# A change to a kernel

A Trainium2 kernel in raw Bass. Each change is traced through the code before it is run; then its result is given, and at the end why.

## The inputs

From the reference program:

~~~python
D_MODEL = 1024
BATCH = 1
SEQ = 256
DEPTH = 2
HEAD_DIM = 64
BRANCH_WIDTH = 256
N_BRANCH = 4
SB_HEADS = 4
Q_BLOCK = 128
S5_GROUPS = 16
S5_GROUP_CH = 16
S5_STATE = 64
S5_WIDTH = S5_GROUPS * S5_GROUP_CH
GLA_HEADS = 4
GLA_DK = 32
GLA_DV = 64
GLA_GATE_RANK = 16
GLA_GATE_NORM = 16.0
GLA_CHUNK = 64
DSA_HEADS = 4
DSA_PATTERNS = ((128, 1), (512, 4), (2048, 16))
DSA_BLOCK = 128
ROPE_THETA = 10000.0
D_FF = 2816
RMS_EPS = 1e-6
IN_SPLITS = (
    3 * SB_HEADS * HEAD_DIM,
    S5_WIDTH,
    GLA_HEADS * GLA_DK,
    GLA_HEADS * GLA_DK,
    GLA_HEADS * GLA_DV,
    GLA_HEADS * GLA_DV,
    GLA_GATE_RANK,
    3 * DSA_HEADS * HEAD_DIM,
    N_BRANCH * D_MODEL,
)
IN_WIDTH = sum(IN_SPLITS)
kernel_name = "hybrid_gated_four_mixer_macaron"
~~~

The reference program's inputs, by name, type and shape:

~~~text
x: float32 [1, 256, 1024]
ffn1_norm: float32 [2, 1024]
ffn1_w_in: float32 [2, 1024, 5632]
ffn1_w_out: float32 [2, 2816, 1024]
mix_norm: float32 [2, 1024]
w_in: float32 [2, 1024, 6672]
s5_lam_re: float32 [2, 16, 64]
s5_lam_im: float32 [2, 16, 64]
s5_log_step: float32 [2, 16]
s5_b_re: float32 [2, 16, 64, 16]
s5_b_im: float32 [2, 16, 64, 16]
s5_c_re: float32 [2, 16, 16, 64]
s5_c_im: float32 [2, 16, 16, 64]
s5_d: float32 [2, 16, 16]
s5_w_glu: float32 [2, 256, 512]
gla_w_gate: float32 [2, 16, 128]
gla_b_gate: float32 [2, 128]
gla_norm: float32 [2, 256]
dsa_q_norm: float32 [2, 64]
dsa_k_norm: float32 [2, 64]
w_branch: float32 [2, 4, 256, 1024]
w_out: float32 [2, 1024, 1024]
ffn2_norm: float32 [2, 1024]
ffn2_w_in: float32 [2, 1024, 5632]
ffn2_w_out: float32 [2, 2816, 1024]
~~~

## The kernel

This version passes the check below. Parts that the changes do not touch are left out, as marked.

~~~python
import math
from contextlib import ExitStack
import numpy as np
import concourse.bass as bass
from concourse import mybir
F32 = mybir.dt.float32
F32R = mybir.dt.float32r
ACT = mybir.ActivationFunctionType
ALU = mybir.AluOpType
AX = mybir.AxisListType
P = 128
LAYERS = 2
T = 256
D = 1024
KT = D // P
DFF = 2816
FT = DFF // P
BW = 256
HEADS = 4
EPS = 1e-6
BLK = 2048
HALF = BLK // 2
QUARTER = BLK // 4
RING = 3
# ... lines 25 to 32 left out
PER_LAYER = 2 * FFN_BLOCKS + MIX_BLOCKS
assert PER_LAYER % RING == 0 and FFN_BLOCKS % RING == 0 and MIX_BLOCKS % RING == 0
NATURAL = {"dq", "dk", "sbv", "dv", "gv"}
SLOT = {name: m for m, name in enumerate(SEQ)}
# ... lines 37 to 42 left out
BY_ACT = [SEQ[m] in NATURAL for m in range(NSEQ)]
NTH = [sum(BY_ACT[i] == BY_ACT[m] and not is_branch(i) for i in range(m + 1)) for m in range(NSEQ)]
EVACUATED = [m for m in range(NSEQ) if not is_branch(m)]
TANH_OF = [1 + max(GATES.index((q, n)) for n in range(4)) for q in range(4)]
def bank_of(m):
# ... lines 48 to 54 stand in the diff
ATT = T + P
GC = 32
NGC = T // GC
GLA_MOST = math.exp(85.0)
STATES = 1024
# ... lines 60 to 71 left out
for _name, _n in [("g_ffn1", KT), ("g_mix", KT), ("g_ffn2", KT), ("gla_norm", 2), ("b_gate", 1),
# ... lines 73 to 79 left out
class PER:
    w_hi = 2 * PER_LAYER
    w_lo = 2 * PER_LAYER
# ... lines 83 to 91 left out
    res = 12
# ... lines 93 to 101 left out
    u_hi = 12
    u_lo = 12
# ... lines 104 to 178 left out
class Steps:
    def __init__(self, eng, sem, layer, per):
        self.eng, self.sem, self.layer, self.per, self.n = eng, sem, layer, per, 0
    def mark(self, ins):
        ins.then_inc(self.sem, 1)
# ... lines 184 to 187 left out
    def link(self, ins):
        self.wait(self.mark(ins))
def build(nc, x_in, stream, params_in, const_in, out):
    ctx = ExitStack()
    with ctx:
        def sb(name, shape, dt=F32):
            return ctx.enter_context(nc.sbuf_tensor(name, shape, dt))
        def sem(name):
            return ctx.enter_context(nc.semaphore(name))
        raw = sb("raw", [P, RING, BLK])
        w_hi = sb("w_hi_t", [P, RING, BLK], F32R)
        w_lo = sb("w_lo_t", [P, RING, BLK], F32R)
        hT = sb("hT", [P, KT, T])
# ... lines 201 to 232 left out
        u_hi, u_lo = u_t[:, 0, :, :], u_t[:, 1, :, :]
# ... lines 234 to 239 left out
        mix_hi = [(h_hi if dt < 2 else u_hi)[:, dt, :] for dt in range(KT)]
        mix_lo = [(h_lo if dt < 2 else u_lo)[:, dt, :] for dt in range(KT)]
# ... lines 242 to 254 left out
        banks = ctx.enter_context(nc.psum_tensor("banks", [P, 8, 512], F32))
        landed = [sem(f"landed{i}") for i in range(RING)]
        s = Signals()
        s.w_hi = sem("w_hi")
        s.w_lo = sem("w_lo")
# ... lines 260 to 268 left out
        s.res = sem("res")
# ... lines 270 to 272 left out
        s.ss = sem("ss")
        s.v = sem("v")
        s.y0 = sem("y0")
        s.rstd = sem("rstd")
        s.row = sem("row")
# ... lines 278 to 285 stand in the diff
        s.tanh = sem("tanh")
        s.s5_exp = sem("s5_exp")
        s.s5_red = sem("s5_red")
        s.s5_trig = sem("s5_trig")
        s.s5_tab = sem("s5_tab")
# ... lines 291 to 342 left out
        s.pb_half = sem("pb_half")
        s.gated = sem("gated")
        s.mixed = sem("mixed")
        s.m_hi = sem("m_hi")
        s.m_lo = sem("m_lo")
# ... lines 348 to 357 stand in the diff
        s_out = sem("out_stored")
        def c(name, rows=P):
            a, n = CONST[name]
            return cst[0:rows, a:a + n]
        def p_(name):
            a, n = PARAM[name]
            return prm[:, a:a + n]
        eps_c, half_pi_c, one_c = (c("scalars")[:, i:i + 1] for i in range(3))
        block = ctx.enter_context(nc.Block())
        @block.sync
# ... lines 368 to 386 stand in the diff
            load(RING + 2, 2)
            sp.dma_start(cst[:, NFIRST:NCONST], const_in[:, NFIRST:NCONST]).then_inc(s_rest, 16)
            for layer in range(LAYERS):
                def next_three(n0):
                    for slot in range(RING):
                        sp.wait_ge(s.w_lo, layer * PER.w_lo + 2 * n0 + 2 * slot + 2)
                        load(layer * PER_LAYER + n0 + slot, slot)
                with sp.Fori(1 if layer == 0 else 0, (FFN_BLOCKS + MIX_BLOCKS) // RING) as t:
                    next_three(t * RING + RING)
                rest = PER_LAYER // RING
                if layer + 1 < LAYERS:
                    sp.wait_ge(s.u_lo, layer * PER.u_lo + 12)
                    sp.dma_start(prm[:, :], params_in[layer + 1]).then_inc(s_params, 16)
                else:
                    rest -= 1
                with sp.Fori((FFN_BLOCKS + MIX_BLOCKS) // RING, rest) as t:
                    next_three(t * RING + RING)
            for q in range(4):
                sp.wait_ge(s.res, (LAYERS - 1) * PER.res + 4 + 8 + q + 1)
                sp.dma_start(out[:, 2 * q:2 * q + 2, :], hT[:, 2 * q:2 * q + 2, :]).then_inc(s_out, 16)
            sp.wait_ge(s_out, 4 * 16)
            sp.wait_ge(s_params, LAYERS * 16)
        @block.tensor
        def _(pe):
            pe.sem_inc(s.w_used, RING)
            def three(o, st, mv, start, stop, inc=None):
                pe.matmul(o, st[0], mv[0], start=start, stop=False, skip_group_check=True)
                pe.matmul(o, st[0], mv[1], start=False, stop=False, skip_group_check=True)
                ins = pe.matmul(o, st[1], mv[0], start=False, stop=stop, skip_group_check=True)
                if inc is not None:
                    ins.then_inc(inc, 1)
            def w(slot, a, n):
                return w_hi[:, slot, a:a + n], w_lo[:, slot, a:a + n]
            def act_tiles(kt, a=0, n=T, where=0):
                return in_hi[where][:, kt, a:a + n], in_lo[where][:, kt, a:a + n]
# ... lines 422 to 428 stand in the diff
                    pe.wait_ge(s.w_lo, layer * PER.w_lo + 2 * b + 8)
                def in_part(b, slot, bank, where, kts, tiles=2):
                    for kt in kts:
                        for ct in range(tiles):
                            last = kt == KT - 1 and ct == tiles - 1
                            three(banks[:, bank, ct * T:(ct + 1) * T], w(slot, kt * 256 + ct * P, P),
                                  act_tiles(kt, where=where), kt == 0 and ct == 0, last, s.w_used if last else None)
                def in_block(b, slot, bank, where=0, tiles=2):
                    block_ready(b)
                    in_part(b, slot, bank, where, range(KT), tiles)
                def wide_block(b, slot, bank, where):
                    block_ready(b)
                    for kt in range(KT):
                        for ct in range(2):
                            st = w(slot, kt * 256 + ct * P, P)
                            pe.matmul(banks[:, bank + ct, :], st[0], in_t[where][:, :, kt, :],
                                      start=kt == 0, stop=False, skip_group_check=True)
                            ins = pe.matmul(banks[:, bank + ct, 0:T], st[1], in_hi[where][:, kt, :],
                                            start=False, stop=kt == KT - 1, skip_group_check=True)
                    ins.then_inc(s.w_used, 1)
                def first_two(b, bank, norm, where):
                    for n, (j, q) in enumerate(STRAIGHT):
                        if q == 0:
                            block_ready(b + j)
                        pe.wait_ge(s.u_lo, layer * PER.u_lo + 4 * norm + q + 1)
                        in_part(b + j, (b + j) % 3, bank + j, where, (2 * q, 2 * q + 1))
                        if n == SS_AFTER:
# ... lines 456 to 470 stand in the diff
                        for tt in range(2):
                            last = kt == KT - 1 and tt == 1
                            three(banks[:, bank, tt * BW:(tt + 1) * BW], act_tiles(kt, tt * P, P),
                                  w(slot, kt * 256, 256), kt == 0 and tt == 0, last,
                                  s.w_used if last else None)
                def sum_squares(norm):
                    pe.wait_ge(s_const, 16)
                    pe.wait_ge(s.sq_sum, layer * PER.sq_sum + norm + 1)
                    pe.wait_ge(s.res, layer * PER.res + 4 * norm + 4)
                    for tt in range(2):
                        for k in range(2):
                            ins = single(banks[:, 7, tt:tt + 1], squares[0][:, k, tt * P:(tt + 1) * P],
                                         c("neg_ones")[:, 0:1], tt == 0 and k == 0, k == 1)
                    ins.then_inc(s.ss, 1)
                def rstd_to_row(norm):
                    pe.wait_ge(s.rstd, layer * PER.rstd + norm + 1)
                    for tt in range(2):
                        ins = single(banks[:, 7, T + tt * P:T + (tt + 1) * P], rstd[:, norm, tt:tt + 1].to_broadcast([P, P]),
                                     c("ident"), tt == 0, True)
                    ins.then_inc(s.row, 1)
                def ffn(f, b0):
                    def out_block(i, b, slot, tiles_first, hi=h_hi, lo=h_lo):
                        block_ready(b)
# ... lines 494 to 496 left out
                        for dt, k in order:
                            first = isinstance(i, int) and i == 0 and k == 0
                            o = banks[:, dt // 2, (dt % 2) * T:(dt % 2 + 1) * T]
                            last = (dt, k) == order[-1]
                            three(o, w(slot, k * D + dt * P, P), (hi[:, k, :], lo[:, k, :]),
# ... lines 502 to 512 stand in the diff
                    pe.wait_ge(s.row_read, layer * PER.row_read + 2 * f + 1)
                    in_block(b0 + 3, b0 % 3, 7, where=f)
                    out_block(0, b0 + 4, (b0 + 1) % 3, False)
                    with pe.Fori(2, FT // 2 - 1) as i:
                        pe.wait_ge(s.h_ab, layer * PER.h_ab + FT * f + 2 * i - 1)
# ... lines 518 to 527 left out
                def mixer():
# ... lines 529 to 534 left out
                    def attend(bank, v, att):
                        for h in range(HEADS):
                            o = banks[64 * (h % 2):64 * (h % 2) + 64, bank, (h // 2) * T:(h // 2 + 1) * T]
                            single(o, v[:, 0, 64 * h:64 * h + 64], att[:, h, 0:T], h < 2, False)
                            ins = single(o[:, P:T], v[:, 1, 64 * h:64 * h + 64], att[:, h, T:ATT], False, True)
                        return ins
                    def s5_in(pair):
# ... lines 542 to 547 left out
                        for part in range(2):
                            for i in (2 * pair, 2 * pair + 1):
                                q = 32 * (i % 4)
                                a = PARAM["s5_b"][0] + (part * 2 + i // 4) * P
                                ins = single(banks[:, 6 + i % 2, part * T:(part + 1) * T], prm[q:q + 32, a:a + P],
                                             s5u[q:q + 32, i // 4, :], part == 0, True)
                        ins.then_inc(s.s5_p, 1)
                    def s5_out(pair):
# ... lines 556 to 558 left out
                        for part in range(2):
                            for i in (2 * pair, 2 * pair + 1):
                                q = 32 * (i % 4)
                                o = banks[q:q + 32, 3, (i // 4) * T:(i // 4 + 1) * T]
                                ins = single(o, s5c[:, part, i, :], st[:, i % 2, part, :], part == 0 and i < 4, part == 1)
                        ins.then_inc(s.s5_y, 1)
# ... lines 565 to 569 left out
                    def sb_suffix(h):
                        pe.wait_ge(s.sb_sp, layer * PER.sb_sp + h + 1)
                        bank = 4 + h % 2
                        single(banks[:, bank, 0:T], c("neg_suffix"), attA[:, h, 0:T], False, False)
                        single(banks[:, bank, P:T], c("neg_ones"), attA[:, h, T:ATT], False, False)
                        single(banks[:, bank, T:ATT], c("neg_suffix"), attA[:, h, T:ATT], False, True) \
                            .then_inc(s.sb_acc, 1)
                    def gla_scores(part):
# ... lines 578 to 581 left out
                        for i in range(4 * part, 4 * part + 4):
                            at = P * i if i < 4 else P * 4 + T * (i - 4)
                            for jt in range(1 if i < 4 else 2):
                                col = GC * i if jt == 0 else T + GC * i - P
                                for h in range(HEADS):
                                    r = slice(32 * h, 32 * h + 32)
                                    ins = single(banks[:, 4 + h, col:col + GC], kd[r, at + jt * P:at + (jt + 1) * P],
                                                 gq[r, GC * i:GC * i + GC], i == 0, True)
                        if part == 1:
                            ins.then_inc(s.gla_att, 1)
# ... lines 592 to 599 left out
                    def dsa_turn(h):
# ... lines 601 to 605 left out
                        for j in range(3):
                            ins = pe.transpose(banks[:, 6 + h % 2, j * P:(j + 1) * P], attB[:, h, j * P:(j + 1) * P],
                                               c("ident"))
                        ins.then_inc(s.dsa_pt, 1)
                    def pieces(m):
# ... lines 611 to 616 left out
                        if m == 4:
                            pe.wait_ge(s.evac_v, layer * PER.evac_v + NTH[SLOT["gg"]])
                            single(banks[:, 2, 0:T], p_("w_gate")[0:16, :], gq[0:16, :]).then_inc(s.gla_z, 1)
# ... lines 620 to 638 left out
                        if m == 15:
# ... lines 640 to 643 left out
                            for side in range(2):
                                for pair in range(2):
                                    for tt in range(2):
                                        ins = pe.transpose(
# ... lines 648 to 650 left out
                            ins.then_inc(s.dsa_t, 1)
# ... lines 652 to 659 left out
                        if m == 21:
# ... lines 661 to 666 left out
                            for ct in range(4):
                                for k in range(2):
                                    a = PARAM["w_glu"][0] + k * 2 * BW + ct * P
                                    ins = single(banks[:, 4 + ct // 2, (ct % 2) * T:(ct % 2 + 1) * T],
                                                 prm[:, a:a + P], s5g[:, 2, k * T:(k + 1) * T], k == 0 and ct % 2 == 0, k == 1)
                            ins.then_inc(s.s5_glu, 1)
# ... lines 673 to 707 left out
                    def out_part(o, kts):
                        b, tiles = b0 + NSEQ + o, OUT_TILES[o]
                        for kt in kts:
                            pe.wait_ge(s.m_lo, layer * PER.m_lo + kt + 1)
                            for ct in range(len(tiles)):
                                last = kt == KT - 1 and ct == len(tiles) - 1
                                col = (tiles[ct] % 2) * T
                                three(banks[:, tiles[ct] // 2, col:col + T],
                                      w(b % 3, kt * P * len(tiles) + ct * P, P), (mix_hi[kt], mix_lo[kt]),
                                      kt == 0 and col == 0, last, s.w_used if last else None)
                    pe.wait_ge(s.evac_v, layer * PER.evac_v + PER.evac_v)
                    block_ready(b0 + NSEQ)
                    out_part(0, range(6))
                    block_ready(b0 + NSEQ + 1)
# ... lines 722 to 724 left out
                    for o in range(2, len(OUT_TILES)):
                        block_ready(b0 + NSEQ + o)
# ... lines 727 to 737 left out
        def _(act):
            def round_half(layer, k, slot, half):
                if half == 0:
                    act.wait_ge(landed[slot], (layer * (PER_LAYER // RING) + k + 1) * 16)
                    act.wait_ge(s.w_used, layer * PER_LAYER + k * RING + slot + 1)
                a = half * HALF
                act.activation(w_hi[:, slot, a:a + HALF], raw[:, slot, a:a + HALF], ACT.Copy) \
                    .then_inc(s.w_hi, 2 if one_tile(k, slot) else 1)
            def round_weights(layer, k, slot):
                round_half(layer, k, slot, 0)
                if not one_tile(k, slot):
                    round_half(layer, k, slot, 1)
            def split_pair(stage, name, q, where=0):
                act.wait_ge(s.res, 4 * stage + q + 1)
                for kt in (2 * q, 2 * q + 1):
                    ins = act.activation(in_hi[where][:, kt, :], hT[:, kt, :], ACT.Copy, scale=p_(name)[:, kt:kt + 1])
                ins.then_inc(s.u_hi, 1)
# ... lines 755 to 779 stand in the diff
                own = Steps(act, s.act, layer, PER.act)
                def second_half(f, j, buf, k, slot):
                    act.wait_ge(s.w_used, layer * PER.w_used + RING * k + slot + 1 + RING)
                    act.wait_ge(s.h_prod, layer * PER.h_prod + FT * f + j - 1)
                    act.activation(ab[:, buf, :, :], banks[:, 4 + 2 * buf:6 + 2 * buf, T:2 * T], ACT.Copy) \
# ... lines 785 to 788 left out
                def hidden_hi(f, j, buf, k=None, slot=None, hi=h_hi):
# ... lines 790 to 792 left out
                    act.activation(hi[:, buf, :], hf[:, buf, :], ACT.Copy).then_inc(s.h_hi, 1)
                def ffn(f):
# ... lines 795 to 799 left out
                    else:
                        hidden_hi(f, 0, 0)
                        round_weights(layer, k0 + 1, 0)
                        silu(f, 1, 1)
                    hidden_hi(f, 1, 1)
                    round_weights(layer, k0 + 1, 1)
                    silu(f, 2, 0)
                    round_weights(layer, k0 + 1, 2)
                    silu(f, 3, 1)
                    round_weights(layer, k0 + 2, 0)
                    hidden_hi(f, 2, 0, k0 + 1, 1)
                    hidden_hi(f, 3, 1)
                    round_weights(layer, k0 + 2, 1)
                    if f == 0:
                        act.wait_ge(s_params, (layer + 1) * 16)
                        act.activation(s5n[:, 0, :], p_("log_step"), ACT.Exp).then_inc(s.s5_exp, 1)
                    def body(i):
                        second_half(f, 2 * i, 0, k0 + i - 1, 2)
                        silu(f, 2 * i, 0)
                        round_weights(layer, k0 + i, 2)
                        hidden_hi(f, 2 * i, 0, k0 + i, 0)
                        round_weights(layer, k0 + i + 1, 0)
# ... lines 822 to 824 left out
                        round_weights(layer, k0 + i + 1, 1)
                    body(2)
                    if f == 0:
# ... lines 828 to 830 left out
                        act.activation(s5n[:, 8, :], s5n[:, 6, :], ACT.Sin, bias=half_pi_c, scale=-1.0) \
# ... lines 832 to 839 left out
                    round_weights(layer, k0 + i, 2)
# ... lines 841 to 846 left out
                    stage, name = layer * 3 + (1 if f == 0 else 3), "g_mix" if f == 0 else "g_ffn1"
                    round_weights(layer, k0 + i + 1, 0)
                    round_weights(layer, k0 + i + 1, 1)
                    if f == 1:
                        act.wait_ge(s_params, (layer + 2) * 16)
                    split_pair(stage, name, 0)
                    square_pair(stage, 0)
                    split_pair(stage, name, 1)
                    square_pair(stage, 1)
                    split_pair(stage, name, 2)
                    split_pair(stage, name, 3)
# ... lines 858 to 877 left out
                def evacuate(m):
                    bank = banks[:, bank_of(m), :]
# ... lines 880 to 882 left out
                    for tt in range(2):
# ... lines 884 to 888 left out
                        ins = act.activation(dst, bank[:, tt * BW:(tt + 1) * BW], ACT.Copy,
                                             scale=rstd[:, 1, tt:tt + 1])
                    ins.then_inc(s.evac_a, 1)
                def pieces(m):
# ... lines 893 to 904 left out
                    if m == 6:
                        act.wait_ge(s.gla_mid, layer * PER.gla_mid + 1)
                        for i in range(NGC):
# ... lines 908 to 910 left out
                            ins = act.activation(gq[:, GC * i:GC * i + GC], gB[:, 0, GC * i:GC * i + GC], ACT.Exp,
                                                 scale=1.0 / 16, bias=gmid[:, 1, i:i + 1])
                        ins.then_inc(s.gla_exp, 1)
# ... lines 914 to 916 left out
                    if m == 9:
                        act.wait_ge(s.dsa_ms, layer * PER.dsa_ms + 1)
                        own.link(act.activation(dms[:, 2, :], dms[:, 1, :], ACT.Ln))
                        act.activation(dms[:, 2, :], dms[:, 2, :], ACT.Exp, scale=-0.5).then_inc(s.dsa_y0, 1)
# ... lines 921 to 923 left out
                    if m == 14:
                        act.wait_ge(s.gla_o, layer * PER.gla_o + 1)
                        act.activation(gn[:, 0, :], banks[:, 2, :], ACT.Copy).then_inc(s.gla_oc, 1)
# ... lines 927 to 930 left out
                    if m == 15:
                        act.wait_ge(s.dsa_t, layer * PER.dsa_t + 1)
                        act.activation(dqT, banks[:, 6, :], ACT.Copy, scale=0.125).then_inc(s.dsa_qk, 1)
                        act.activation(dkT, banks[:, 7, :], ACT.Copy).then_inc(s.dsa_qk, 1)
# ... lines 935 to 940 left out
                    if m == 16:
                        act.wait_ge(s.gla_v, layer * PER.gla_v + 1)
                        own.link(act.activation(gn[:, 3, :], gn[:, 1, :], ACT.Ln))
                        act.activation(gn[:, 3, :], gn[:, 3, :], ACT.Exp, scale=-0.5).then_inc(s.gla_y0, 1)
                    if m in (19, 20):
                        for h in (2 * m - 38, 2 * m - 37):
                            act.wait_ge(s.dsa_pt, layer * PER.dsa_pt + h + 1)
                            act.activation(attB[:, h, :], banks[:, 6 + h % 2, 0:ATT], ACT.Copy) \
# ... lines 949 to 952 left out
                    if m == 21:
# ... lines 954 to 956 left out
                        act.activation(s5g[:, 1, :], banks[:, 5, :], ACT.Tanh, scale=0.25).then_inc(s.s5_sig, 1)
# ... lines 958 to 961 left out
                def mixed_hi(dt):
# ... lines 963 to 965 left out
                    act.activation(mix_hi[dt], U[:, dt, :], ACT.Copy, scale=0.5).then_inc(s.m_hi, 1)
                def mixer():
                    k0 = FFN_BLOCKS // RING
                    for m in range(NSEQ):
                        if BY_ACT[m]:
                            evacuate(m)
                        if is_branch(m):
# ... lines 973 to 975 left out
                            round_weights(layer, k0 + m // RING + 1, m % RING)
# ... lines 977 to 979 left out
                        round_weights(layer, k0 + m // RING + 1, m % RING)
# ... lines 981 to 986 left out
                    for o in range(len(OUT_TILES) - 1):
                        m = NSEQ + o
                        round_weights(layer, k0 + m // RING + 1, m % RING)
                        if o < 3:
                            split_pair(layer * 3 + 2, "g_ffn2", o, where=1)
                            square_pair(layer * 3 + 2, o)
                    split_pair(layer * 3 + 2, "g_ffn2", 3, where=1)
                    square_pair(layer * 3 + 2, 3)
                    round_weights(layer, (FFN_BLOCKS + MIX_BLOCKS) // RING, 2)
# ... lines 996 to 1000 left out
        def _(dve):
            dve.sem_inc(s.w_lo, 2 * RING)
            def half_rest(layer, k, slot, half):
                a = half * HALF
                dve.wait_ge(s.w_hi, layer * PER.w_hi + 2 * (k * RING + slot) + half + 1)
                dve.tensor_tensor(w_lo[:, slot, a:a + HALF], raw[:, slot, a:a + HALF],
                                  w_hi[:, slot, a:a + HALF].bitcast(F32), ALU.subtract) \
                    .then_inc(s.w_lo, 2 if one_tile(k, slot) else 1)
            def rest_of_weights(layer, k, slot):
                half_rest(layer, k, slot, 0)
                if not one_tile(k, slot):
                    half_rest(layer, k, slot, 1)
            def split_pair(stage, name, q, where=0):
                dve.wait_ge(s.u_hi, 4 * stage + q + 1)
                for kt in (2 * q, 2 * q + 1):
                    ins = dve.scalar_tensor_tensor(out=in_lo[where][:, kt, :], in0=hT[:, kt, :],
                                                   scalar=p_(name)[:, kt:kt + 1],
                                                   in1=in_hi[where][:, kt, :].bitcast(F32),
                                                   op0=ALU.mult, op1=ALU.subtract)
                ins.then_inc(s.u_lo, 1)
            def add_squares(done):
                for q in range(4):
                    dve.wait_ge(s.sq, 4 * done + q + 1)
                ins = dve.tensor_tensor(squares[0], squares[0], squares[1], ALU.add)
                ins.then_inc(s.sq_add, 1)
                dve.tensor_tensor(squares[2], squares[2], squares[3], ALU.add).then_inc(s.sq_add, 1)
# ... lines 1027 to 1054 stand in the diff
                own = Steps(dve, s.dve, layer, PER.dve)
                def newton(v, y, t, o):
                    own.link(dve.tensor_tensor(t, y, y, ALU.mult))
                    own.link(dve.tensor_tensor(t, t, v, ALU.mult))
                    own.link(dve.tensor_scalar(t, t, -0.5, 1.5, ALU.mult, ALU.add))
                    own.link(dve.tensor_tensor(o, y, t, ALU.mult))
# ... lines 1061 to 1072 left out
                def reduce_angles():
                    N = lambda i: s5n[:, i, :]
                    dve.wait_ge(s.s5_exp, layer * PER.s5_exp + 1)
                    dve.tensor_tensor(N(1), p_("lam_re"), N(0), ALU.mult)
                    own.link(dve.tensor_tensor(N(3), p_("lam_im"), N(0), ALU.mult))
# ... lines 1078 to 1085 left out
                    own.mark(dve.tensor_tensor(N(9), p_("lam_re"), p_("lam_re"), ALU.mult))
                    own.link(dve.tensor_tensor(N(10), p_("lam_im"), p_("lam_im"), ALU.mult))
                    own.link(dve.tensor_tensor(N(9), N(9), N(10), ALU.add))
                    dve.reciprocal(N(10), N(9)).then_inc(s.s5_rden, 1)
                def scale(f, j, buf, k, slot, bank=None):
# ... lines 1091 to 1093 left out
                    bank = 4 + buf if bank is None else bank
                    dve.tensor_tensor(ab[:, buf, :, :], banks[:, bank, :].rearrange("p (c t) -> p c t", c=2),
# ... lines 1096 to 1108 left out
                def hidden_lo(f, j, buf, hi=h_hi, lo=h_lo):
                    dve.wait_ge(s.h_hi, layer * PER.h_hi + FT * f + j + 1)
                    dve.tensor_tensor(lo[:, buf, :], hf[:, buf, :], hi[:, buf, :].bitcast(F32), ALU.subtract) \
                        .then_inc(s.h_lo, 1)
                def ffn(f):
                    k0 = ffn_steps(f)
                    scale(f, 0, 0, k0, 0)
                    if (layer, f) == (0, 0):
                        scale(f, 1, 1, k0, 1)
# ... lines 1118 to 1120 left out
                    else:
                        product(f, 0, 0)
                        hidden_lo(f, 0, 0)
                        rest_of_weights(layer, k0 + 1, 0)
                        scale(f, 1, 1, k0, 1)
                        product(f, 1, 1)
                    hidden_lo(f, 1, 1)
                    rest_of_weights(layer, k0 + 1, 1)
                    scale(f, 2, 0, k0, 2, 6)
                    product(f, 2, 0)
                    rest_of_weights(layer, k0 + 1, 2)
                    scale(f, 3, 1, k0 + 1, 0, 7)
# ... lines 1133 to 1159 left out
                    def residual(q):
# ... lines 1161 to 1164 left out
                        dve.scalar_tensor_tensor(out=hT[:, 2 * q:2 * q + 2, :].rearrange("p a t -> p (a t)"),
                                                 in0=banks[:, q, :], scalar=0.5,
                                                 in1=hT[:, 2 * q:2 * q + 2, :].rearrange("p a t -> p (a t)"),
                                                 op0=ALU.mult, op1=ALU.add).then_inc(s.res, 1)
                    def split(q):
                        dve.wait_ge(s.res, layer * PER.res + 4 + 8 * f + q + 1)
# ... lines 1171 to 1190 left out
                def s5_rotate(pair):
# ... lines 1192 to 1197 left out
                    bank = banks[:, 6:8, :].rearrange("p i (c t) -> p i c t", c=2)
                    wide = lambda x: x[:, i:i + 2, :].unsqueeze(2).to_broadcast([P, 2, 2, T])
                    dve.tensor_tensor(s5x[:, :, 0, :, :], bank, wide(rotC), ALU.mult)
                    dve.tensor_tensor(s5x[:, :, 1, :, :], bank, wide(rotS), ALU.mult).then_inc(s.s5_rot, 1)
# ... lines 1202 to 1204 left out
                    dve.tensor_tensor(im, im, s5x[:, :, 1, 0, :], ALU.subtract).then_inc(s.s5_x, 1)
                def s5_scan(pair):
                    dve.wait_ge(s.s5_x, layer * PER.s5_x + pair + 1)
                    for i in (2 * pair, 2 * pair + 1):
                        decay = s5n[:, 2, i:i + 1].to_broadcast([P, T])
                        for part in range(2):
                            ins = dve.tensor_tensor_scan(s5x[:, i % 2, 1, part, :], decay, s5x[:, i % 2, 0, part, :],
                                                         0.0, ALU.mult, ALU.add)
                    ins.then_inc(s.s5_scan, 1)
                def branch_lo(n, turn, y, scale):
                    dve.wait_ge(s.b_hi, layer * PER.b_hi + turn + 1)
                    dve.scalar_tensor_tensor(out=b_lo[:, n, :, :].rearrange("p a t -> p (a t)"), in0=y, scalar=scale,
                                             in1=b_hi[:, n, :, :].rearrange("p a t -> p (a t)").bitcast(F32),
                                             op0=ALU.mult, op1=ALU.subtract).then_inc(s.b_lo, 1)
# ... lines 1219 to 1240 left out
                def pieces(m):
# ... lines 1242 to 1349 left out
                    if m == 20:
# ... lines 1351 to 1355 left out
                        for k in range(2):
                            ins = dve.scalar_tensor_tensor(
                                out=yb[:, 1, k, :], in0=gn[:, 0, k * T:(k + 1) * T], scalar=p_("gla_norm")[:, k:k + 1],
                                in1=gn[:, 2, k * T:(k + 1) * T], op0=ALU.mult, op1=ALU.mult)
                        ins.then_inc(s.y, 1)
# ... lines 1361 to 1368 left out
                def gate(dt):
# ... lines 1370 to 1377 left out
                    bank = 4 + 2 * (dt % 2)
# ... lines 1379 to 1387 left out
                def evacuate(m):
                    dve.wait_ge(s.w_used, layer * PER.w_used + FFN_BLOCKS + m + 1 + RING)
                    bank, factor = banks[:, bank_of(m), :].rearrange("p (c t) -> p c t", c=2), 1.0
# ... lines 1391 to 1396 left out
                    elif SEQ[m] == "gg":
                        dst, bank, n = gq[:, :].unsqueeze(1), bank[:, 0:1, :], 1
# ... lines 1399 to 1404 left out
                def mixer():
# ... lines 1406 to 1428 left out
                    for o, tiles in enumerate(OUT_TILES):
                        m = NSEQ + o
                        q = tiles[0] // 2
                        if o != 3:
                            dve.wait_ge(s.w_used, layer * PER.w_used + RING * (k0 + m // RING) + m % RING + 1 + RING)
                            x = hT[:, 2 * q:2 * q + 2, :].rearrange("p a t -> p (a t)")
                            dve.tensor_tensor(x, banks[:, q, :], x, ALU.add).then_inc(s.res, 1)
                            dve.wait_ge(s.res, layer * PER.res + 8 + q + 1)
# ... lines 1437 to 1450 left out
        def _(pool):
# ... lines 1452 to 1638 left out
        put("g_ffn1", tiles(i["ffn1_norm"][layer]))
# ... lines 1640 to 1678 left out
~~~

## The check

Each version is built for the chip and then run in the instruction-level simulator with its race detector on. The run must end, and the outputs must be finite and agree with the reference within bounds. A version can fail by a data race, a semaphore race, a deadlock, NaN or inf, wrong values, a read of memory that it has not written, or a refusal by the build. The simulator fills memory that was never written with NaN and refuses most reads of bytes that still belong to an earlier tile.

## Change 1, to the kernel above

~~~diff
--- before.py
+++ after.py
@@ -48,7 +48,8 @@
     return EVACUATED.index(m) % 2
 STRAIGHT = [(j, q) for j in range(2) for q in range(4)]
 SS_AFTER, ROW_AFTER = 3, 5
-HALVES = [(j, q) for half in range(2) for j in range(2) for q in (2 * half, 2 * half + 1)]
+FIRST_U = [(0, 1), (1, 2), (2, 4), (4, 8)]
+FIRST_W = [(0, 0, 1), (0, 1, 2), (1, 0, 2), (2, 0, 2), (0, 2, 4), (1, 2, 4), (2, 2, 4)]
 S5_AT = (1, 5, 9, 13)
 LAST_OF_U = (3, 3)
 MIXED_AT = [((0,), (1,)), ((), ()), ((), ()), ((2, 3, 4, 5), (6, 7))]
@@ -278,8 +279,10 @@
         s.row_read = sem("row_read")
         s.u_hi = sem("u_hi")
         s.u_lo = sem("u_lo")
-        s.q_hi = sem("first_quarter_hi")
-        s.q_lo = sem("first_quarter_lo")
+        s.first_u_hi = sem("first_u_hi")
+        s.first_u_lo = sem("first_u_lo")
+        s.first_w_hi = sem("first_w_hi")
+        s.first_w_lo = sem("first_w_lo")
         s.warm = sem("warm")
         s.evac_v = sem("evac_v")
         s.evac_a = sem("evac_a")
@@ -348,10 +351,9 @@
         s.dve = sem("dve")
         s.act = sem("act")
         s.pool = sem("pool")
-        s_x = [sem(f"x_landed{q}") for q in range(3)]
+        s_x = [sem(f"x_landed{n}") for n in range(len(FIRST_U))]
         s_gain = sem("gains_landed")
-        s_first = [sem(f"first_quarter_landed{q}") for q in range(2)]
-        s_second = sem("second_half_landed")
+        s_first = [sem(f"first_piece_landed{n}") for n in range(len(FIRST_W))]
         s_const = sem("const_landed")
         s_rest = sem("rest_of_const_landed")
         s_params = sem("params_landed")
@@ -368,19 +370,25 @@
         def _(sp):
             def load(n, slot):
                 sp.dma_start(raw[:, slot, :], stream[n]).then_inc(landed[slot], 16)
+            def first_x(n):
+                a, b = FIRST_U[n]
+                sp.dma_start(hT[:, a:b, :], x_in[:, a:b, :]).then_inc(s_x[n], 16)
+            def first_weights(n):
+                slot, a, b = FIRST_W[n]
+                sp.dma_start(raw[:, slot, a * 256:b * 256], stream[slot][:, a * 256:b * 256]).then_inc(s_first[n], 16)
+            first_x(0)
             sp.dma_start(prm[:, 0:NGAIN], params_in[0][:, 0:NGAIN]).then_inc(s_gain, 16)
-            for q in range(2):
-                a = QUARTER * q
-                sp.dma_start(hT[:, 2 * q:2 * q + 2, :], x_in[:, 2 * q:2 * q + 2, :]).then_inc(s_x[q], 16)
-                sp.dma_start(raw[:, 0, a:a + QUARTER], stream[0][:, a:a + QUARTER]).then_inc(s_first[q], 16)
-            sp.dma_start(raw[:, 1, 0:HALF], stream[1][:, 0:HALF]).then_inc(s_second, 16)
-            sp.dma_start(hT[:, 4:8, :], x_in[:, 4:8, :]).then_inc(s_x[2], 16)
-            sp.dma_start(raw[:, 0, HALF:BLK], stream[0][:, HALF:BLK]).then_inc(landed[0], 16)
-            sp.dma_start(raw[:, 1, HALF:BLK], stream[1][:, HALF:BLK]).then_inc(landed[1], 16)
-            load(2, 2)
+            first_x(1)
+            first_weights(3)
+            first_x(2)
+            for n in (4, 5, 6):
+                first_weights(n)
+            first_x(3)
+            for slot in range(RING):
+                sp.dma_start(raw[:, slot, HALF:BLK], stream[slot][:, HALF:BLK]).then_inc(landed[slot], 16)
             sp.dma_start(cst[:, 0:NFIRST], const_in[:, 0:NFIRST]).then_inc(s_const, 16)
             for n in range(2):
-                sp.wait_ge(s.w_lo, 2 * RING + 3 + n)
+                sp.wait_ge(s.w_lo, 2 * RING + 2 + 2 * n)
                 load(RING + n, n)
             sp.dma_start(prm[:, NGAIN:NPARAM], params_in[0][:, NGAIN:NPARAM]).then_inc(s_params, 16)
             sp.wait_ge(s.w_lo, 2 * RING + 6)
@@ -422,7 +430,7 @@
             def single(o, st, mv, start=True, stop=True):
                 return pe.matmul(o, st, mv, start=start, stop=stop, skip_group_check=True)
             pe.wait_ge(s.warm, 1)
-            for _ in range(7):
+            for _ in range(6):
                 single(banks[:, 7, 0:T], attB[:, 0, 0:P], attB[:, 0, 0:T])
             for layer in range(LAYERS):
                 def block_ready(b):
@@ -456,15 +464,28 @@
                             sum_squares(norm)
                         if n == ROW_AFTER:
                             rstd_to_row(norm)
-                def very_first_two(bank):
-                    for n, (j, q) in enumerate(HALVES):
-                        if n == 0:
-                            pe.wait_ge(s.q_lo, 1)
+                def very_first_three(bank):
+                    for n, (j, a, b) in enumerate(FIRST_W):
+                        if a < 2:
+                            pe.wait_ge(s.first_u_lo, b)
                         else:
-                            pe.wait_ge(s.w_lo, 2 * RING + 1 + n // 2)
-                        pe.wait_ge(s.u_lo, q + 1)
-                        in_part(j, j, bank + j, 0, (2 * q, 2 * q + 1))
-                    sum_squares(0)
+                            pe.wait_ge(s.u_lo, 2)
+                        pe.wait_ge(s.first_w_lo, n + 1)
+                        in_part(j, j, bank + j, 0, range(a, b))
+                    for j in range(3):
+                        for q in (2, 3):
+                            pe.wait_ge(s.u_lo, q + 1)
+                            if q == 2:
+                                pe.wait_ge(s.first_w_lo, len(FIRST_W) + j + 1)
+                            else:
+                                pe.wait_ge(s.w_lo, 2 * RING + 2 * j + 2)
+                            if j < 2 or q == 2:
+                                in_part(j, j, bank + j, 0, (2 * q, 2 * q + 1))
+                        if j == 1:
+                            sum_squares(0)
+                    in_part(2, 2, bank + 2, 0, (6,))
+                    rstd_to_row(0)
+                    in_part(2, 2, bank + 2, 0, (7,))
                 def natural_block(b, slot, bank):
                     block_ready(b)
                     for kt in range(KT):
@@ -502,11 +523,7 @@
                                   first and dt % 2 == 0, False, s.w_used if last else
                                   (s.ffn_acc if tiles_first and k == 1 and dt % 2 == 1 else None))
                     if layer == 0 and f == 0:
-                        very_first_two(4)
-                        block_ready(2)
-                        in_part(2, 2, 6, 0, range(6))
-                        rstd_to_row(0)
-                        in_part(2, 2, 6, 0, (6, 7))
+                        very_first_three(4)
                     else:
                         first_two(b0, 4, 2 * f, f)
                         in_block(b0 + 2, (b0 + 2) % 3, 6, where=f)
@@ -755,25 +772,45 @@
             def square_pair(stage, q):
                 act.wait_ge(s.res, 4 * stage + q + 1)
                 act.activation(squares[q], hT[:, 2 * q:2 * q + 2, :], ACT.Square).then_inc(s.sq, 1)
+            for n in range(3):
+                slot, a, b = FIRST_W[n]
+                act.dma_start(raw[:, slot, a * 256:b * 256], stream[slot][:, a * 256:b * 256]).then_inc(s_first[n], 16)
             act.wait_ge(s_gain, 16)
             act.activation(nrm[:, 0, :], prm[:, 0:2], ACT.Silu)
             act.wait_ge(s.w_used, RING)
-            def first_hi(slot, a, n, signal):
-                act.activation(w_hi[:, slot, a:a + n], raw[:, slot, a:a + n], ACT.Copy).then_inc(signal, 1)
-            for q in range(2):
-                split_pair(0, "g_ffn1", q)
-                act.wait_ge(s_first[q], 16)
-                first_hi(0, QUARTER * q, QUARTER, s.q_hi if q == 0 else s.w_hi)
-            act.wait_ge(s_second, 16)
-            first_hi(1, 0, HALF, s.w_hi)
-            split_pair(0, "g_ffn1", 2)
-            split_pair(0, "g_ffn1", 3)
-            for slot in range(2):
+            def first_u(n):
+                act.wait_ge(s_x[n], 16)
+                for kt in range(*FIRST_U[n]):
+                    ins = act.activation(u_hi[:, kt, :], hT[:, kt, :], ACT.Copy, scale=p_("g_ffn1")[:, kt:kt + 1])
+                    if kt >= 2 and kt % 2 == 1:
+                        ins.then_inc(s.u_hi, 1)
+                if n < 2:
+                    ins.then_inc(s.first_u_hi, 1)
+            def first_hi(slot, a, b, signal, n=1):
+                act.activation(w_hi[:, slot, a:b], raw[:, slot, a:b], ACT.Copy).then_inc(signal, n)
+            def first_weights(n):
+                slot, a, b = FIRST_W[n]
+                act.wait_ge(s_first[n], 16)
+                first_hi(slot, a * 256, b * 256, s.first_w_hi)
+            def first_half(slot):
                 act.wait_ge(landed[slot], 16)
-                first_hi(slot, HALF, HALF, s.w_hi)
+                first_hi(slot, HALF, HALF + QUARTER, s.first_w_hi)
+                first_hi(slot, HALF + QUARTER, BLK, s.w_hi, 2)
+            first_u(0)
+            first_weights(0)
+            first_u(1)
+            act.sem_inc(s.u_hi, 1)
+            for n in (1, 2, 3):
+                first_weights(n)
+            first_u(2)
+            for n in (4, 5, 6):
+                first_weights(n)
+            first_u(3)
+            first_half(0)
+            first_half(1)
             for q in range(4):
                 square_pair(0, q)
-            round_weights(0, 0, 2)
+            first_half(2)
             round_weights(0, 1, 0)
             act.wait_ge(s_const, 16)
             for layer in range(LAYERS):
@@ -1027,28 +1064,49 @@
                 dve.wait_ge(s.sq_add, 2 * done + 2)
                 dve.tensor_tensor(squares[0], squares[0], squares[2], ALU.add).then_inc(s.sq_sum, 1)
             dve.wait_ge(s_gain, 16)
-            def first_rest(slot, a, n, signal):
-                dve.tensor_tensor(w_lo[:, slot, a:a + n], raw[:, slot, a:a + n],
-                                  w_hi[:, slot, a:a + n].bitcast(F32), ALU.subtract).then_inc(signal, 1)
-            for q in range(2):
-                dve.wait_ge(s_x[q], 16)
-                dve.sem_inc(s.res, 1)
-                dve.wait_ge(s.res, q + 1)
-                split_pair(0, "g_ffn1", q)
-                dve.wait_ge(s.q_hi if q == 0 else s.w_hi, 1)
-                first_rest(0, QUARTER * q, QUARTER, s.q_lo if q == 0 else s.w_lo)
-            dve.wait_ge(s.w_hi, 2)
-            first_rest(1, 0, HALF, s.w_lo)
-            dve.wait_ge(s_x[2], 16)
-            dve.sem_inc(s.res, 2)
-            dve.wait_ge(s.res, 4)
-            split_pair(0, "g_ffn1", 2)
-            split_pair(0, "g_ffn1", 3)
-            for slot in range(2):
-                dve.wait_ge(s.w_hi, 3 + slot)
-                first_rest(slot, HALF, HALF, s.w_lo)
+            def first_u(n):
+                a, b = FIRST_U[n]
+                if n < 2:
+                    dve.wait_ge(s.first_u_hi, n + 1)
+                for kt in range(a, b):
+                    if kt >= 2 and kt % 2 == 0:
+                        dve.wait_ge(s.u_hi, kt // 2 + 1)
+                    ins = dve.scalar_tensor_tensor(out=u_lo[:, kt, :], in0=hT[:, kt, :],
+                                                   scalar=p_("g_ffn1")[:, kt:kt + 1], in1=u_hi[:, kt, :].bitcast(F32),
+                                                   op0=ALU.mult, op1=ALU.subtract)
+                    if kt >= 2 and kt % 2 == 1:
+                        ins.then_inc(s.u_lo, 1)
+                if n < 2:
+                    ins.then_inc(s.first_u_lo, 1)
+            def first_rest(slot, a, b, signal, n=1):
+                dve.tensor_tensor(w_lo[:, slot, a:b], raw[:, slot, a:b],
+                                  w_hi[:, slot, a:b].bitcast(F32), ALU.subtract).then_inc(signal, n)
+            def first_weights(n):
+                slot, a, b = FIRST_W[n]
+                dve.wait_ge(s.first_w_hi, n + 1)
+                first_rest(slot, a * 256, b * 256, s.first_w_lo)
+            def first_half(slot):
+                dve.wait_ge(s.first_w_hi, len(FIRST_W) + slot + 1)
+                first_rest(slot, HALF, HALF + QUARTER, s.first_w_lo)
+                dve.wait_ge(s.w_hi, 2 * slot + 2)
+                first_rest(slot, HALF + QUARTER, BLK, s.w_lo, 2)
+            first_u(0)
+            first_weights(0)
+            first_u(1)
+            for n in (1, 2, 3):
+                first_weights(n)
+            dve.sem_inc(s.u_lo, 1)
+            first_u(2)
+            for n in (4, 5, 6):
+                first_weights(n)
+            first_u(3)
+            for n in range(len(FIRST_U)):
+                dve.wait_ge(s_x[n], 16)
+            dve.sem_inc(s.res, 4)
+            first_half(0)
+            first_half(1)
             add_squares(0)
-            rest_of_weights(0, 0, 2)
+            first_half(2)
             rest_of_weights(0, 1, 0)
             dve.wait_ge(s_const, 16)
             for layer in range(LAYERS):
~~~

### Trace

1. The hunks in order.
 - Constants: `HALVES` goes. `FIRST_U` (four column ranges of x) and `FIRST_W` (seven pieces of slots 0 to 2) arrive.
 - Semaphores: `q_hi` and `q_lo` become `first_u_hi/lo` and `first_w_hi/lo`.
 - DMA semaphores: `s_x` grows from 3 to 4, `s_first` from 2 to 7, and `s_second` goes.
 - SP: new initial DMA order into `hT` and `raw`, with reload waits of 2*RING+2+2n.
 - PE: six warm matmuls instead of seven. `very_first_three` fills banks 4, 5 and 6 and places `sum_squares(0)` and `rstd_to_row(0)` (bank 7).
 - ACT: three DMAs on its own queue, then rounding by pieces, plus `sem_inc(s.u_hi, 1)`.
 - DVE: the matching remainders, `sem_inc(s.u_lo, 1)` and `sem_inc(s.res, 4)`.

2. Coverage of `raw`. Each unit is 256 columns. Slot 0 gets (0,1), (1,2), (2,4), slot 1 gets (0,2), (2,4), and slot 2 gets (0,2), (2,4). Each slot has columns 0..1023 = `HALF`. ACT issues n=0,1,2; SP issues 3, then 4,5,6. Every piece is issued once on its own semaphore. SP then issues `raw[:, slot, HALF:BLK]` for three slots, one `landed[slot]` +16 each. `hT` gets 0, 1, 2..3, 4..7, all eight tiles. DMAs from ACT are HWDGE and legal by the Trainium skill's DMA page. No byte is missing.

3. `first_w_hi`. ACT order is pieces 0; 1,2,3; 4,5,6, giving 1..7, then `first_half(0)` 8, `first_half(1)` 9, and after the squares `first_half(2)` 10. DVE waits `n + 1` for pieces and `len(FIRST_W) + slot + 1` = 8, 9, 10. DVE's own order gives the same numbering in `first_w_lo`. PE waits n+1 = 1..7, then 8, 9, 10 for j = 0, 1, 2. Each value has one meaning.

4. `w_hi` and `w_lo`. Each `first_half` ends with +2, so `w_hi` is 2, 4, 6, and DVE waits `2 * slot + 2`. `w_lo` starts at 6 and becomes 8, 10, 12. PE waits `2 * RING + 2 * j + 2` = 8, 10, 12. Later counts such as `half_rest(0,1,0,0)`, waiting `w_hi` 2*3+0+1 = 7, find the base of 6 they expect. The totals agree.

5. Can SP's reload overwrite `raw` still being read? n=0 waits 8, reached by slot 0's last remainder; n=1 waits 10, slot 1's; slot 2 waits `2 * RING + 6` = 12. DVE is strict FIFO by the Trainium skill's PSUM page, and its last quarter follows all earlier reads of that slot. ACT's reads precede through `w_hi` and `first_w_hi`. `landed[0]` reached 16 before that, so the second DMA does not share an in-flight count with the first. `round_half(0,1,0,0)` then waits 32. The reload is safe.

6. `u_hi`. ACT: kt=0 gives `first_u_hi` 1 and kt=1 gives 2. Next comes `act.sem_inc(s.u_hi, 1)`, making `u_hi` 1, then kt=3 gives 2, kt=5 gives 3, kt=7 gives 4. Could the sequencer increment, which does not wait for the engine, release a reader early? DVE waits on `first_u_hi` for kt 0 and 1, and on `kt // 2 + 1` = 2, 3, 4 for kt 2, 4, 6. Value 2 needs kt=3's completion on top of the sequencer's one. The sequencer executes its increment before dispatching kt=2, and no printed wait asks for 1. The stage total is 4, as `split_pair` with `4 * stage + q + 1` needs.

7. `u_lo`. `dve.sem_inc(s.u_lo, 1)` stands before `first_u(2)`, so kt=3 makes it 2, kt=5 3, kt=7 4. PE: pieces with a < 2 wait `first_u_lo >= b`: (0,0,1) waits 1; (0,1,2), (1,0,2), (2,0,2) wait 2. Pieces 4..6 use kt 2,3 and wait `u_lo` 2. Then q=2 (kt 4,5) waits 3 and q=3 (kt 6,7) waits 4. The early increment frees nothing.

8. `hT` on DVE. The direct `s_x` wait before the remainder is gone. Who orders the DMA with DVE's read? ACT does `act.wait_ge(s_x[n], 16)` before the activations whose increments DVE waits on. A full 16 means the data landed. `raw` follows the same chain. `prm` gains are covered by `s_gain` on both engines.

9. `s.res`. DVE waits all four `s_x`, then increments by 4 at once. ACT's squares wait 1..4 and PE waits 4; all need that one increment. Earlier code waited on the value afterwards; are those waits missed? The later writers of `hT` with `s.res` are residuals, issued after it on the same DVE and behind far more waits. DVE instructions may be in flight at the increment, yet they only read `hT`, as the squares do. No hazard.

10. Matmul groups. For bank 4, kt=0, ct=0 has start; ct=1 starts with cleared bits and overwrites. The later pieces accumulate kt 1, 2..3, 4..5, 6..7. Banks 5 and 6 likewise, with bank 6 taking 0..1, 2..3, 4..5, 6, 7. Each kt appears once in each bank. Interleaving is across banks, so no start clears another group's bits. Are the `q == 3` columns ready for slot 2? The loop waits `w_lo` 12 and `u_lo` 4 without computing, and `in_part(..., (6,))` and `(7,)` follow. `w_used` increments once per slot at kt=7: 4, 5, 6.

11. Deadlock. PE at `sum_squares(0)` waits `sq_sum`, which DVE's `add_squares(0)` makes after `first_half(1)`. That waits ACT's squares, which follow ACT's `first_half(1)` and need `s.res`, incremented before DVE's `first_half(0)`. PE reaches this point needing only first_w_lo 9 and w_lo 10, already made. After it, `first_half(2)` runs free of PE. ACT's `round_weights(0,1,0)` needs `w_used` 4, given by slot 0 at j=0 before `sum_squares`, and `landed[0]` 32, given after `w_lo` 8. `rstd_to_row(0)` waits `rstd`, whose producer is left out; `ss` is raised earlier, before slot 2's kt 4..7, and slot 2's kt=7 came after the row before as well. No cycle among printed lines.

12. Overwrites of `w_hi[0]`: ACT waits `w_used` 4, whose last matmul followed `w_lo` 8, so DVE and PE have finished with slot 0. `w_lo[0]` is reached only through `w_hi` 7, behind that same wait.

13. Each changed instruction carries at most one `then_inc`: for n < 2 kt is 0 or 1 and the odd-kt branch is closed. Operands repeat the shape of the old `split_pair`. The new code names `u_hi`/`u_lo` where the old used `in_hi[0]`/`in_lo[0]`; that definition is left out, so the identity is unproved. Semaphores grow by 7 against the 256 on the core, of which some are reserved.

14. Weighing: no fault was found. The riskiest new access is DVE's read of `hT` with no wait of its own, closed by `act.wait_ge(s_x[n], 16)` in front of the activation that raises `first_u_hi` or `u_hi`. Next is SP's reload at `w_lo` 8, closed by the +2 on slot 0's last quarter. The forecast is a pass, with the left-out `in_hi` definition as the residue.

Verdict before the run: it passes the check (chance of passing: 90 in 100).

### Result

The version passed the check. It also gave the right result on a Trainium2 chip.

## Why change 1 passed

A near version failed with a semaphore race:

~~~text
SemaphoreRace: Activation (I-6668) increments semaphore 124:u_hi from 3 to 4 and is not ordered after DVE (I-8120)'s wait for it >= 1, which can be met by Activation (I-6656) (incremented it to 1) and also by this update: on hardware the wait may pass after either.
~~~

From that version to this one:

~~~diff
--- before.py
+++ after.py
@@ -800,4 +800,5 @@
             first_weights(0)
             first_u(1)
+            act.sem_inc(s.u_hi, 1)
             for n in (1, 2, 3):
                 first_weights(n)
@@ -806,5 +807,4 @@
                 first_weights(n)
             first_u(3)
-            act.sem_inc(s.u_hi, 1)
             first_half(0)
             first_half(1)
@@ -1071,5 +1071,5 @@
                 for kt in range(a, b):
                     if kt >= 2 and kt % 2 == 0:
-                        dve.wait_ge(s.u_hi, kt // 2)
+                        dve.wait_ge(s.u_hi, kt // 2 + 1)
                     ins = dve.scalar_tensor_tensor(out=u_lo[:, kt, :], in0=hT[:, kt, :],
                                                    scalar=p_("g_ffn1")[:, kt:kt + 1], in1=u_hi[:, kt, :].bitcast(F32),
~~~

`u_hi` is raised both by ACT engine instructions and by one `act.sem_inc`, and the Trainium skill's PSUM page says the sequencer waits only for dispatch of earlier instructions, not completion.

In the near version `act.sem_inc(s.u_hi, 1)` followed `first_u(3)`, after kt=3, 5 and 7. DVE waited `kt // 2` = 1, 2, 3. The message shows it: I-6668 takes `u_hi` from 3 to 4, which is that bare increment, the fourth and last of the stage, and the wait for >= 1 can be met by I-6656 (to 1, kt=3) or by I-6668. On a chip the bare increment could release DVE before `u_hi[:, 2, :]` and `u_hi[:, 3, :]` are written (not run).

Here the bare increment stands before `first_u(2)` and the wait is `kt // 2 + 1` = 2, 3, 4. Value 2 needs the bare 1 plus kt=3's completion, 3 needs kt=5's, 4 needs kt=7's, and ACT's queue is strict FIFO. No printed wait asks for 1. On DVE, `dve.sem_inc(s.u_lo, 1)` likewise precedes `first_u(2)`, while PE waits 2, 3, 4. The rule comes from the message and the PSUM page.

The trace in hindsight. The forecast was right. Step 6 decided it: it asked whether the sequencer's increment could release a reader early and closed it with `kt // 2 + 1`; step 7 did the same for `u_lo`. Step 14 nevertheless ranked the `hT` read as riskiest, above this counter.
Step 11 is false in "needing only first_w_lo 9 and w_lo 10": before `sum_squares(0)` PE also waits `u_lo` 4, and inside it `s_const` 16 and `s.res` 4. None depends on PE's later work, so its finding stands.
Step 11 rests on the left-out producer of `rstd`, and step 13 leaves open whether `in_hi[0]` is `u_hi`. The passing simulator run and the right result on the chip settle both for this kernel.

To carry over. When a bare `sem_inc` tops up a semaphore that engine instructions also raise, and it is ordered neither after a wait that does not count it nor after the increments which that wait counts, one cure is to place it before those instructions in program order and raise by its amount every wait that does not yet count it, so that no wait's value can be met by the bare increment in place of a completion.
